# A change to a kernel

A Trainium2 kernel in Tile for eight cores. Each change is traced through the code before it is run; then its result is given, and at the end why.

## The inputs

From the reference program:

~~~python
D_MODEL = 1024
BATCH = 1
SEQ = 128
DEPTH = 2
DEC_BATCH = 1
DEC_SEQ = 512
PAST_LEN = 128
GRID_W = 64
HEAD_DIM = 64
NA_HEADS = 8
NA_WIDTH = NA_HEADS * HEAD_DIM
FNET_GROUPS = 4
FNET_GROUP_DIM = 128
FNET_WIDTH = FNET_GROUPS * FNET_GROUP_DIM
WIN_ROWS = 8
WIN_COLS = 16
D_FF = 2816
N_SUB = 3
N_MOD = 3 * N_SUB
IN_WIDTH = 3 * NA_WIDTH + FNET_WIDTH + 2 * D_MODEL
Q_BLOCK = 128
ATTN_SCALE = HEAD_DIM ** -0.5
ALPHA = (2 * DEPTH) ** 0.25
BETA = (8 * DEPTH) ** -0.25
LN_EPS = 1e-5
NEG_INF = -1e30
kernel_name = 'hybrid_fnet_natten_macaron_deepnorm_step'
_drawn_inputs = setup_float32
def setup_float32(seed: int = 0) -> dict:
    key = jax.random.key(0)
    ks = jax.random.split(key, 20)
    nrm = lambda k_, shape, s: jax.random.normal(k_, shape, jnp.float32) * s
    return {
        'x_prompt': nrm(ks[0], (BATCH, SEQ, D_MODEL), 1.0),
        'x_sample': nrm(ks[1], (DEC_BATCH, DEC_SEQ, D_MODEL), 1.0),
        'cache_k': nrm(ks[2], (DEC_BATCH, DEPTH, NA_HEADS, PAST_LEN, HEAD_DIM), 1.0),
        'cache_v': nrm(ks[3], (DEC_BATCH, DEPTH, NA_HEADS, PAST_LEN, HEAD_DIM), 1.0),
        'c': nrm(ks[4], (DEC_BATCH, D_MODEL), 1.0),
        'c_ctx': nrm(ks[5], (D_MODEL,), 1.0),
        'w_ada': nrm(ks[6], (DEPTH, D_MODEL, N_MOD * D_MODEL), 0.5 * D_MODEL ** -0.5),
        'b_ada': nrm(ks[7], (DEPTH, N_MOD * D_MODEL), 0.01),
        'ln_g': 1.0 + nrm(ks[8], (DEPTH, N_SUB, D_MODEL), 0.01),
        'ln_b': nrm(ks[9], (DEPTH, N_SUB, D_MODEL), 0.01),
        'w_ff1_up': nrm(ks[10], (DEPTH, D_MODEL, 2 * D_FF), D_MODEL ** -0.5),
        'w_ff1_down': nrm(ks[11], (DEPTH, D_FF, D_MODEL), BETA * D_FF ** -0.5),
        'w_in': nrm(ks[12], (DEPTH, D_MODEL, IN_WIDTH), D_MODEL ** -0.5),
        'rpb': nrm(ks[13], (DEPTH, NA_HEADS, 2 * WIN_ROWS - 1, 2 * WIN_COLS - 1), 0.02),
        'w_fourier': nrm(ks[14], (DEPTH, FNET_WIDTH, D_MODEL), BETA * FNET_WIDTH ** -0.5),
        'w_na_out': nrm(ks[15], (DEPTH, NA_WIDTH, D_MODEL), BETA * NA_WIDTH ** -0.5),
        'w_out': nrm(ks[16], (DEPTH, D_MODEL, D_MODEL), BETA * D_MODEL ** -0.5),
        'w_ff2_up': nrm(ks[17], (DEPTH, D_MODEL, 2 * D_FF), D_MODEL ** -0.5),
        'w_ff2_down': nrm(ks[18], (DEPTH, D_FF, D_MODEL), BETA * D_FF ** -0.5),
    }
def setup_float32(seed=0):
    import zlib
    import numpy as np
    out = dict(_drawn_inputs(seed))
    spreads = {}
    factors = {'cache_k': 8.0, 'cache_v': 8.0, 'b_ada': 4.264, 'rpb': 8.0, 'w_na_out': 3.68}
    for name, (base, spread) in spreads.items():
        noise = np.random.default_rng([zlib.crc32(name.encode()), seed]).standard_normal(out[name].shape)
        drawn = base * np.exp(spread * noise) if base else spread * noise
        out[name] = __import__('jax').numpy.asarray(drawn.astype(out[name].dtype))
    for name, factor in factors.items():
        out[name] = (out[name] * factor).astype(out[name].dtype)
    return out
def setup_inputs():
    return {k: jnp.asarray(v).astype(jnp.bfloat16) for k, v in setup_float32(0).items()}
~~~

## The kernel

This version passes the check below. Parts that the changes do not touch are left out, as marked.

~~~python
import numpy as np
import ml_dtypes
import concourse.bass as bass
from concourse import mybir
BF = mybir.dt.bfloat16
F32 = mybir.dt.float32
I32 = mybir.dt.int32
ALU = mybir.AluOpType
AF = mybir.ActivationFunctionType
AX_X = mybir.AxisListType.X
DEPTH, D, KC = 2, 1024, 8
FF, FFC = 2816, 352
FT = [(0, 128), (128, 256), (256, 352)]
TOK = 80
CHUNKS = [(0, 40), (40, 80)]
T = 40
N = 8 * T
# ... lines 18 to 24 stand in the diff
def input_shard_spec():
    return {
        "x_prompt": (None, ALL, None),
        "x_sample": (None, ALL, None),
# ... lines 29 to 34 left out
def _consts():
    bf = ml_dtypes.bfloat16
# ... lines 37 to 40 left out
    c128, s128 = np.cos(a) / np.sqrt(128), np.sin(a) / np.sqrt(128)
    cs = np.zeros((8, 128, 128))
    for r in range(8):
        h = (r % 2) * 64
        cs[r, :, :64] = c128[:, h:h + 64]
        cs[r, :, 64:] = s128[:, h:h + 64]
    c["csmix"] = cs.astype(bf)
# ... lines 48 to 62 stand in the diff
            q = 16 * jq + cl
            c0 = min(max(q - 8, 0), 48)
# ... lines 65 to 71 stand in the diff
    cn = {k: nc.inline_tensor(v, name="k_" + k) for k, v in _consts().items()}
    from contextlib import ExitStack
    with ExitStack() as es:
        E = lambda **kw: es.enter_context(tc.sbuf_pool(**kw))
        cp = E(name="cp", bufs=1)
# ... lines 77 to 80 left out
        sq = E(name="sq", bufs=1)
        ps_mm = es.enter_context(tc.psum_pool(name="psmm", bufs=5))
        ps_tr = es.enter_context(tc.psum_pool(name="pstr", bufs=2))
        ps_st = es.enter_context(tc.psum_pool(name="psst", bufs=1))
        def mm_tile():
            return ps_mm.tile([128, 512], F32, name="mm")
        def tr_tile():
            return ps_tr.tile([128, 1024], BF, name="tr")
# ... lines 89 to 94 left out
        def load(out, in_):
            d = nc.sync.dma_start(out=out, in_=in_)
            if gate_ins[0] is not None:
                tc.add_manual_dep(d.ins, gate_ins[0].ins.name, SYNC, reason="prefetch pacing")
        todo = []
        def pump(us, inst=None):
            if inst is not None:
                gate(inst)
            while todo and us > 0:
                cost, fn = todo.pop(0)
                us -= cost
                fn()
        ident = cp.tile([128, 128], BF, name="ident")
        ones = cp.tile([128, 128], BF, name="ones")
# ... lines 109 to 115 stand in the diff
        nc.scalar.dma_start(out=crow[0:8, :], in_=ins["c_ctx"][:].rearrange("(k p) -> k p", p=128))
        nc.scalar.dma_start(out=crow[8:16, :], in_=ins["c"][0].rearrange("(k p) -> k p", p=128))
        nc.vector.memset(ones[:], 1.0 / D)
        nc.vector.memset(qscale[0:64, :], 0.125)
        nc.vector.memset(qscale[64:128, :], 1.0)
        eps = cp.tile([128, 1], F32, name="eps")
        junk = cp.tile([128, 1], F32, name="junk")
        nc.vector.memset(eps[:], 1e-5)
        def act_set(fn):
            nc.scalar.activation(junk[:], eps[:], fn)
        HALF = (slice(0, 4), slice(4, 8))
        w_ada = ins["w_ada"]
        def load_ada(l, base, per, c0, c1, q):
            t = wa.tile([128, KC, 384], BF, name="ada")
            def go(k0, k1):
                load(t[:, k0:k1, 0:c1 - c0], w_ada[l, 128 * k0:128 * k1, bass.ds(pid * per + (base + c0), c1 - c0)].rearrange("(k p) n -> p k n", p=128))
            for k0, k1 in ((0, 4), (4, 8)):
                q.append((1.2, lambda k0=k0, k1=k1: go(k0, k1)))
# ... lines 134 to 141 stand in the diff
        csmix = cp.tile([128, 128], BF, name="csmix")
        dftp = cp.tile([128, 2, 128], BF, name="dftp")
        dfts = cp.tile([128, 2, 4, 512], BF, name="dfts")
        def load_ff(l, which, q):
            wu, wd = ins["w_ff%d_up" % which], ins["w_ff%d_down" % which]
# ... lines 147 to 149 left out
            def up(t, base, k0, k1):
                load(t[:, k0:k1, :], wu[l, 128 * k0:128 * k1, bass.ds(pid * FFC + base, FFC)].rearrange("(k p) n -> p k n", p=128))
            def down():
                load(d[:, 0:2, :], wd[l, 0:256, :].rearrange("(t p) n -> p t n", p=128))
                load(d[0:96, 2, :], wd[l, 256:352, :])
            q += [(1.1, lambda: up(g, FF, 0, 4)), (1.1, lambda: up(g, FF, 4, 8)), (1.1, lambda: up(a, 0, 0, 4)), (1.1, lambda: up(a, 0, 4, 8)), (2.2, down)]
            return a, g, d
        ff_w = {}
        at_w = {}
# ... lines 159 to 166 stand in the diff
        wo = cp.tile([128, KC, D], BF, name="wo")
        def load_attn(l, q):
            wi = ins["w_in"]
            qv = w1.tile([128, KC, 128], BF, name="wqv")
            k = w1.tile([128, KC, 64], BF, name="wk")
            f = w1.tile([128, KC, 128], BF, name="wf")
            gg = w1.tile([128, KC, 256], BF, name="wgg")
# ... lines 174 to 180 left out
            q += [(.75, lambda: col(qv[:, :, 0:64], 0, 64)), (.75, lambda: col(qv[:, :, 64:128], 1024, 64)), (.75, lambda: col(k[:], 512, 64)),
                  (1.5, lambda: col(f[:], 1536, 128, pid // 2)), (1.6, lambda: col(gg[:], 2048, 256))]
            q += [(1.6, lambda n=n, p0=p0, c0=c0: lnf(n, p0, c0)) for n, p0 in (("w_na_out", 0), ("w_fourier", 64)) for c0 in (0, 4)]
            q += [(1.6, lambda k0=k0: lwo(k0)) for k0 in (0, 2, 4, 6)]
            return dict(qv=qv, k=k, f=f, gg=gg, nf=nf)
        M0 = cp.tile([128, 8, 3, 2], F32, name="M0")
# ... lines 187 to 201 stand in the diff
            inc = cc.remote_dma_broadcast_einops(out_ap, in_ap, remote_sem=s, **pat)
            cc.wait_inc(s, inc, acquire=[acquire])
        AG = dict(repeat="R p f -> S p R f")
        A2A = dict(rearrange="R p S f -> S p R f")
        trx = tr_tile()
# ... lines 207 to 215 stand in the diff
                i = nc.vector.tensor_copy(raw[c][:, ks], xT[:, ks, CHUNKS[c][0]:CHUNKS[c][1]])
                send_u(c, h, raw[c])
            return i
        send_raw(0)
        tr = tr_tile()
        nc.tensor.transpose(tr[:, 72:88], crow[:], ident[0:16, 0:16])
        sc = cp.tile([128, 2, KC], BF, name="sc")
        nc.scalar.activation(sc[:].rearrange("p t k -> p (t k)"), tr[:, 72:88], AF.Silu)
        def ada_mm(pieces):
            pm = mm_tile()
# ... lines 226 to 240 left out
        cols = cp.tile([128, 240], F32, name="cols")
        nc.vector.tensor_copy(cols[:, 0:72], tr[:, 0:72])
        nc.vector.tensor_scalar(cols[:, 8:16], cols[:, 8:16], 1.0, None, ALU.add)
        def late_cols():
            tr = tr_tile()
# ... lines 246 to 269 left out
        def sub_params(l, i, nxt, gate=False):
            P = {}
            if gate:
                P["gate"] = gate_cols(l, i, 0.5)
            ag = sp.tile([128, 2, KC], F32, name="agb")
            nc.vector.tensor_scalar(ag[:, 0], lng(l, i), ALPHA, None, ALU.mult)
            nc.vector.tensor_scalar(ag[:, 1], lnb(l, i), ALPHA, None, ALU.mult)
            P["ag"] = ag
            if nxt:
                nl, ni = nxt
                g2 = sp.tile([128, KC, 2], F32, name="g2s")
                b2 = sp.tile([128, KC, 2], F32, name="b2s")
                scl = modv[nl][:, 3 * ni + 1]
                nc.vector.scalar_tensor_tensor(g2[:], scl, 1.0, lng(l, i).unsqueeze(2).broadcast_to([128, KC, 2]), ALU.add, ALU.mult)
                nc.vector.scalar_tensor_tensor(b2[:], scl, 1.0, lnb(l, i).unsqueeze(2).broadcast_to([128, KC, 2]), ALU.add, ALU.mult)
                nc.vector.tensor_tensor(b2[:], b2[:], modv[nl][:, 3 * ni], ALU.add)
# ... lines 286 to 313 stand in the diff
            a, b = CHUNKS[ch]
            for k in range(KC):
                shift, scale = (modv[0][:, m, k] for m in (0, 1))
                for kind, lo, hi in parts(a, b):
                    v = U[ch][:, k // 4, :, k % 4, lo:hi]
                    if (kind if ch == 0 else k % 2) or k > 4:
                        eng = nc.vector if kind else nc.gpsimd
                        i = eng.tensor_scalar(v, v, scale[:, kind:kind + 1], shift[:, kind:kind + 1], ALU.mult, ALU.add)
                    else:
                        nc.scalar.activation(v, v, AF.Identity, scale=scale[:, kind:kind + 1], bias=shift[:, kind:kind + 1])
            return i
        entry(0)
# ... lines 326 to 332 stand in the diff
            while any(streams):
                for x in streams:
                    if x:
                        x.pop(0)()
        class Norm:
# ... lines 338 to 343 stand in the diff
                if 0 in hs:
                    self.s = sq.tile([128, KC, w], F32, name=f"s{key}")
                    self.st = sp.tile([128, KC, 2, w], BF, name=f"st{w}")
                s, st = self.s, self.st
                for h in hs:
                    ks = HALF[h]
                    self.getp(h, s, self.P, self.a, self.b)
                    nc.scalar.activation(st[:, ks, 1, :], s[:, ks], AF.Square)
                    nc.vector.tensor_copy(st[:, ks, 0, :], s[:, ks])
            def stats(self):
                w = self.w
                pst = self.pst = ps_st.tile([128, 512], F32, name="pst")
                for k in range(KC):
                    nc.tensor.matmul(pst[:, 0:2 * w], lhsT=ones[:], rhs=self.st[:, k].rearrange("p s t -> p (s t)"), start=(k == 0), stop=(k == KC - 1))
            def wide(self, ap, n=KC):
                return ap.unsqueeze(1).broadcast_to([128, n, self.w])
            def center(self, eng, ks):
                P, w, d, u, mean = self.P, self.w, self.d, self.u, self.mean
# ... lines 362 to 367 left out
            def rsq(self, *others):
                key, P, pst, w = self.key, self.P, self.pst, self.w
# ... lines 370 to 395 left out
            def carry(self):
                if self.last is not None:
                    return
                P, w = self.P, self.w
                bt = lambda ap: ap.unsqueeze(2).broadcast_to([128, KC, w])
                x2 = sq.tile([128, KC, w], F32, name="x2")
                nc.gpsimd.tensor_tensor(x2[:], self.d[:], self.wide(self.rstd[:]), ALU.mult)
                nc.gpsimd.tensor_tensor(x2[:], x2[:], bt(P["ag"][:, 0]), ALU.mult)
                nc.gpsimd.tensor_tensor(AXT[:, :, self.a:self.b], x2[:], bt(P["ag"][:, 1]), ALU.add)
            def apply(self):
                key, P, u, w = self.key, self.P, self.u, self.w
                if self.last is None:
                    us = sq.tile([128, KC, w], BF, name=f"us{key}")
                else:
                    us = self.xo = sq.tile([128, KC, w], BF, name=f"xo{w}")
                def fin(eng, ks):
                    if self.last is None:
                        by_kind(eng, self.a, self.b, us[:, ks], u[:, ks], P["b2"][:, ks], ALU.add)
                    else:
                        eng.tensor_tensor(us[:, ks], u[:, ks], lnb(*self.last)[:, ks].unsqueeze(2).broadcast_to([128, 4, w]), ALU.add)
                for eng, ks in zip((nc.vector, nc.gpsimd), HALF):
# ... lines 417 to 426 stand in the diff
                for h, eng in enumerate((nc.scalar.copy, nc.vector.tensor_copy)):
                    tro = tr_tile()
                    for k in range(4):
                        nc.tensor.transpose(tro[0:w, 128 * k:128 * k + 128], xo[:, 4 * h + k, :], ident[:])
                    self.sent = eng(xsf[p0:p0 + w, 512 * h:512 * h + 512], tro[0:w, 0:512])
                xr = XR[p0:p0 + w]
                xchg(xr, xsf[p0:p0 + w, :], xr, **AG)
                def store(after=None):
                    for kind, lo, hi in parts(self.a, self.b):
                        if kind == 0:
                            d = nc.sync.dma_start(out=outs[0][0].rearrange("(r t) d -> t r d", t=16), in_=XR[0:16, :, :])
                        else:
                            c = self.a + lo - 16
                            d = nc.sync.dma_start(out=outs[1][0].rearrange("(r c) d -> c r d", c=64)[c:c + hi - lo], in_=XR[p0 + lo:p0 + hi])
# ... lines 441 to 449 stand in the diff
                self.w, self.cols, self.pe_sum, self.loads = ff_w[l, which], cols, pe_sum, loads
                self.p = {}
                self.h = [sq.tile([128, 3, 8 * (t1 - t0)], BF, name=f"h{c}") for c, (_, t0, t1) in enumerate(cols)]
                self.yr, off = [], [0, 0]
                for i, t0, t1 in cols:
                    n = 32 * (t1 - t0)
                    self.yr.append([YR[i][:, off[i] + h * n:off[i] + h * n + n].rearrange("p (r f) -> p r f", r=8) for h in range(2)])
# ... lines 457 to 462 stand in the diff
            def up_mm(self, ch, t):
                a_w, g_w, _ = self.w
                i, t0, t1 = self.cols[ch]
                f0, f1 = FT[t]
                m, n = f1 - f0, 8 * (t1 - t0)
                self.p[ch, t] = mm_tile(), mm_tile()
                for pt, w in zip(self.p[ch, t], (g_w, a_w)):
                    for k in range(KC):
                        nc.tensor.matmul(pt[0:m, 0:n], lhsT=w[:, k, f0:f1], rhs=U[i][:, k // 4, :, k % 4, t0:t1], start=(k == 0), stop=(k == KC - 1))
            def up_ew(self, ch, t):
                m, n = FT[t][1] - FT[t][0], 8 * self.norm[ch].w
                pg, pa = self.p[ch, t]
                sg = sp.tile([128, N], F32, name="sg")
                nc.scalar.activation(sg[0:m, 0:n], pg[0:m, 0:n], AF.Silu)
                def one():
                    i = nc.vector.tensor_tensor(self.h[ch][0:m, t, :], sg[0:m, 0:n], pa[0:m, 0:n], ALU.mult)
                    if t < 2 and ch < 2:
                        pump(self.loads[ch][t], i)
                return [one]
            def down(self, ch, n0, n1):
# ... lines 483 to 492 left out
                for n in range(n0, n1):
                    src = pys[n - n0][:, 0:8 * w].rearrange("p (r t) -> p r t", t=w)
# ... lines 495 to 502 left out
            def reduce(self, ch, h, s, P, a, b):
                yr, n = self.yr[ch][h], 4 * self.norm[ch].w
                if ch in self.pe_sum:
                    py = mm_tile()
# ... lines 507 to 518 left out
        def ffn_head(f, prev=None, late=None):
# ... lines 520 to 529 left out
            else:
                weave(f.up_ew(0, 0))
            f.up(0, 1)
            if prev:
                prev.stats()
                prev.rsq()
# ... lines 536 to 542 stand in the diff
            P = None if mid else params()
            if mid:
                mid()
            p = f.norm[0]
            f.up_mm(1, 0)
            p.gather(P, hs=(0,))
            weave(f.up_ew(1, 0))
            p.gather(hs=(1,))
            f.up_mm(1, 1)
            if not P:
                P = params()
                p.P = P
            p.stats()
            p.rsq(f.up_ew(1, 1))
# ... lines 557 to 569 stand in the diff
                self.l, self.W = l, at_w[l]
                self.qv = w1.tile([128, 640], BF, name="qv")
                self.kT = w1.tile([64, 640], BF, name="kT")
                self.fT = w1.tile([128, 640], BF, name="fT")
                self.oys = [sq.tile([128, 8, T], BF, name=f"oys{c}") for c in range(2)]
                self.gs = [sq.tile([128, 8, 2, T], BF, name=f"gs{c}") for c in range(2)]
                self.norm = [Norm(c, *CHUNKS[c], lambda *z, c=c: self.residual(c, *z)) for c in range(2)]
                self.pw = [[], []]
# ... lines 578 to 607 stand in the diff
                l, qv, kT = self.l, self.qv, self.kT
                tr = tr_tile()
                nc.tensor.transpose(tr[:, 0:64], qv[64:128, 0:128], ident[64:128, 64:128])
                trk = tr_tile()
                nc.tensor.transpose(trk[:, 0:64], kT[:, 0:128], ident[0:64, 0:64])
                kv = self.kv = sp.tile([128, 2, 64], BF, name="kv")
                nc.vector.tensor_copy(kv[:, 1], tr[:, 0:64])
                nc.vector.tensor_copy(kv[:, 0], trk[:, 0:64])
                xchg(KVR[l][:], kv[:].rearrange("p a b -> p (a b)"), KVR[l][:], **AG)
            def kv_out(self):
# ... lines 618 to 631 stand in the diff
                if j < 0:
                    nk = 128
                    nc.tensor.matmul(pS[:, 0:128], lhsT=qv[0:64, 0:128], rhs=kT[:, 0:128], start=True, stop=True)
                else:
# ... lines 636 to 642 stand in the diff
                pS, nk = self.S[j]
                nm = sq.tile([128, 1], F32, name=f"nm{j}")
                nc.vector.tensor_reduce(nm[:], pS[:, 0:nk], AX_X, ALU.max, negate=True)
                pr = sq.tile([128, 384], BF, name=f"pr{j}")
                sm = sq.tile([128, 1], F32, name=f"sm{j}")
                nc.scalar.activation(pr[:, 0:nk], pS[:, 0:nk], AF.Exp, bias=nm[:], accum_out=sm[:])
                self.S[j] = pr, sm, nk
            def soft_b(self, j):
                pr, sm, nk = self.S[j]
                ri = sq.tile([128, 1], F32, name=f"ri{j}")
                nc.vector.reciprocal(ri[:], sm[:])
                pump(1.1 if j > 1 else 0, nc.vector.tensor_scalar(pr[:, 0:nk], pr[:, 0:nk], ri[:], None, ALU.mult))
                self.S[j] = pr, nk
            def value(self, j):
                l = self.l
                pr, nk = self.S[j]
                tr = tr_tile()
                for t in range(nk // 128):
                    nc.tensor.transpose(tr[:, 128 * t:128 * t + 128], pr[:, 128 * t:128 * t + 128], ident[:])
                pT = sp.tile([128, 384], BF, name="pT")
                nc.vector.tensor_copy(pT[:, 0:nk], tr[:, 0:nk])
                self.S[j] = pT, nk
            def pv(self, j):
# ... lines 666 to 680 left out
                else:
                    c0 = 16 * j - 24
                    nc.scalar.copy(oys[1][0:64, :, c0:c0 + 16], o3)
            def mix_prompt(self):
                pm2 = mm_tile()
                fm = self.fmp = sq.tile([128, 128], BF, name="fmp")
                nc.tensor.matmul(pm2[:, 0:128], lhsT=self.fT[:, 0:128], rhs=csmix[:], start=True, stop=True)
                nc.vector.tensor_copy(fm[:], pm2[:, 0:128])
            def dft_prompt(self):
                py2 = mm_tile()
# ... lines 691 to 704 stand in the diff
                    for s in range(2):
                        nc.tensor.matmul(py[64:128, 0:n], lhsT=fm[:, t, 64 * s:64 * s + 64],
                                         rhs=dfts[:, s, t, :].rearrange("p (r c) -> p r c", c=64)[:, :, c0:c1],
                                         start=(t == 0 and s == 0), stop=(t == 3 and s == 1))
                p3 = py[64:128, 0:n].rearrange("p (r c) -> p r c", c=c1 - c0)
                nc.vector.tensor_copy(self.oys[ch][64:128, :, T - (c1 - c0):T], p3)
            def send_o(self, ch):
                xchg(OR[ch][:], self.oys[ch][:], OR[ch][:], **A2A)
            def branches(self, ch):
# ... lines 714 to 716 left out
                view = lambda pt: pt[:, 0:4 * T].rearrange("p (k t) -> p k t", k=4)
                for h, ks in enumerate(HALF):
                    pb, pa = mm_tile(), mm_tile()
# ... lines 720 to 738 left out
            def residual(self, ch, h, s, P, a, b):
                ks = HALF[h]
                by_kind(nc.vector, a, b, s[:, ks], self.pw[ch][h], P["gate"][:, ks], ALU.mult)
                nc.vector.tensor_tensor(s[:, ks], s[:, ks], AXT[:, ks, a:b], ALU.add)
        def attn_main(A, prev, params):
            A.qkvf(0, "qv")
# ... lines 745 to 795 stand in the diff
            A.gate_ew(1, 0)
            A.soft_b(2)
            A.soft_b(3)
            A.gate_ew(1, 1)
            act_set(AF.Sqrt)
            A.out(0)
# ... lines 802 to 807 stand in the diff
            n0.stats()
            A.pv(2)
            A.pv(3)
            A.send_o(1)
            n0.rsq()
            n0.apply()
# ... lines 814 to 818 left out
        def ffn_last(f, params, prev, late):
# ... lines 820 to 823 left out
            P = params()
# ... lines 825 to 829 left out
            n[0].stats()
            f.up_mm(2, 0)
            n[0].rsq(f.up_ew(2, 0))
            f.up(2, 1)
            n[0].apply()
            f.up(2, 2)
# ... lines 836 to 844 stand in the diff
            n[2].gather(P)
            store1 = n[1].flush()
            n[2].stats()
            n[2].rsq()
            n[2].apply()
# ... lines 850 to 864 stand in the diff
        todo += wo_late
        def mods1():
            late_cols()
            ada_send(*ada_mm(ada1), M1, "1")
# ... lines 869 to 879 stand in the diff
        f = FFN(0, 2)
        def mods2():
            ada_send(*ada_mm(ada2), M2, "2")
        def params2():
            fin_mods(1, 0, 9, M2)
# ... lines 885 to 894 stand in the diff
~~~

## The check

Each version is built for the chip and then run in the instruction-level simulator with its race detector on. The run must end, and the outputs must be finite and agree with the reference within bounds. A version can fail by a data race, a semaphore race, a deadlock, NaN or inf, wrong values, a read of memory that it has not written, or a refusal by the build. The simulator fills memory that was never written with NaN and refuses most reads of bytes that still belong to an earlier tile. Tile gives a tile its slot at its first write; tiles of one tag take their slots in the order in which the code first writes them, while other ready work may be reordered; a deadlock over slots is found when the kernel is built.

## Change 1, to the kernel above

~~~diff
--- before.py
+++ after.py
@@ -18,7 +18,8 @@
 ALPHA = (2 * DEPTH) ** 0.25
 WS = [0, 8, 24, 32]
 JT = [0, 1, 1, 2]
-OFFS = [15, 7, -1]
+OFFS = [0, -8, -16]
+PAD, RW = 16, 272
 NEG = -1e30
 ALL = ("core_a", "core_b", "hbm")
 GROUPS = [list(range(8))]
@@ -48,15 +49,9 @@
     c["dftp"] = np.stack([c128, -s128]).astype(bf)
     j = np.arange(512)
     a = 2 * np.pi * np.outer(j, j) / 512
-    c["dfts"] = (np.stack([np.cos(a), -np.sin(a)]) / np.sqrt(512)).astype(bf)
-    g = np.zeros((2, 124, 63, 8), np.float32)
-    for kt in range(2):
-        for rr in range(4):
-            for dc in range(31):
-                for m in range(63):
-                    if dc == 46 - m:
-                        g[kt, rr * 31 + dc, m, 7 - (kt * 4 + rr)] = 1.0
-    c["onehot"] = g.astype(bf)
+    d = np.stack([np.cos(a), -np.sin(a)]) / np.sqrt(512)
+    c["dfts"] = d.reshape(2, 8, 4, 16, 512).transpose(0, 2, 3, 1, 4).reshape(2, 512, 512).astype(bf)
+    c["flip"] = np.eye(128, dtype=np.float32)[::-1].astype(bf)
     mask = np.zeros((16, 8, 3, 32, 8), np.float32)
     for t, (jq, ws) in enumerate([(0, 0), (1, 8), (3, 32)]):
         for cl in range(16):
@@ -65,7 +60,7 @@
             for kl in range(32):
                 if not (c0 <= ws + kl < c0 + 16):
                     mask[cl, :, t, kl, :] = NEG
-    c["mask"] = mask.reshape(128, 3, 32, 8).astype(bf)
+    c["mask"] = mask.reshape(128, 3, 32, 8)[::-1].astype(bf)
     return c
 def kernel(tc, ins, outs):
     nc = tc.nc
@@ -109,7 +104,8 @@
         qscale = cp.tile([128, 1], F32, name="qscale")
         crow = cp.tile([16, 128], BF, name="crow")
         rows0 = cp.tile([72, 128], BF, name="rows0")
-        xrow = cp.tile([TOK, D], BF, name="xrow")
+        xsf = cp.tile([112, D], BF, name="xsf")
+        xrow = xsf[0:TOK]
         nc.scalar.dma_start(out=xrow[16:80, :], in_=ins["x_sample"][0])
         nc.scalar.dma_start(out=xrow[0:16, :], in_=ins["x_prompt"][0])
         nc.scalar.dma_start(out=ident[:], in_=cn["ident"][:])
@@ -134,8 +130,11 @@
             return t
         rows1 = cp.tile([72, 128], BF, name="rows1")
         rowsl = cp.tile([96, 128], BF, name="rowsl")
-        rp = cp.tile([16, 248], BF, name="rp")
-        ohot = cp.tile([124, 2, 63, 8], BF, name="ohot")
+        rpad = cp.tile([2, 512], BF, name="rpad")
+        nc.vector.memset(rpad[:], 0.0)
+        rbuf = nc.dram_tensor("rpb_padded", [2, 512], BF)
+        bx = cp.tile([128, DEPTH, RW], BF, name="bx")
+        flip = cp.tile([128, 128], BF, name="flip")
         maskt = cp.tile([128, 3, 32, 8], BF, name="maskt")
         kctx = cp.tile([128, DEPTH, 64], BF, name="kctx")
         vctx = cp.tile([128, DEPTH, 64], BF, name="vctx")
@@ -159,8 +158,8 @@
         ada0 = load_ada(0, 0, 384, 0, 384, todo)
         ff_w[0, 1] = load_ff(0, 1, todo)
         pump(3)
+        load(rpad[:, PAD:PAD + 465], ins["rpb"][:].rearrange("l h a b -> (l h) (a b)"))
         load(rows0[:], ins["b_ada"][0].rearrange("(r p) -> r p", p=128))
-        rpb_ap = ins["rpb"][:]
         late = [(.1, lambda: load(rowsl[0:48, :], ins["ln_g"][:].rearrange("l i (k p) -> (l i k) p", p=128))),
                 (.1, lambda: load(rowsl[48:96, :], ins["ln_b"][:].rearrange("l i (k p) -> (l i k) p", p=128))),
                 (.1, lambda: load(rows1[:], ins["b_ada"][1].rearrange("(r p) -> r p", p=128)))]
@@ -187,15 +186,16 @@
         M1 = cp.tile([128, 8, 6, 2], F32, name="M1")
         M2 = cp.tile([128, 8, 9, 2], F32, name="M2")
         U = [cp.tile([128, 2, 8, 4, T], BF, name=f"U{c}") for c in range(2)]
+        UA = cp.tile([128, 2, 8, 4, 24], BF, name="UA")
+        UB = cp.tile([128, 2, 8, 4, 16], BF, name="UB")
         YR = [cp.tile([128, 16 * N // 2], BF, name=f"YR{c}") for c in range(2)]
         OR = [cp.tile([128, 8, T], BF, name=f"OR{c}") for c in range(2)]
         GR = [cp.tile([128, 8, 2, T], BF, name=f"GR{c}") for c in range(2)]
         XR = wo
         KVR = [cp.tile([128, 8, 128], BF, name="KVR")] * 2
-        shared = [M0, M1, M2, *U, *YR, *OR, *GR, XR, KVR[0]]
-        xsf = cp.tile([112, D], BF, name="xsf")
+        shared = [M0, M1, M2, *U, UA, UB, *YR, *OR, *GR, XR, KVR[0]]
         AXT = cp.tile([128, KC, TOK], F32, name="AXT")
-        cc = es.enter_context(tc.collective(replica_groups=GROUPS, shared_outs=[t[:] for t in shared], sems=64))
+        cc = es.enter_context(tc.collective(replica_groups=GROUPS, shared_outs=[t[:] for t in shared], sems=72))
         sem_it = iter(cc.sems)
         def xchg(out_ap, in_ap, acquire, **pat):
             s = next(sem_it)
@@ -207,9 +207,9 @@
         xT = trx[:, 0:KC * TOK].rearrange("p (k t) -> p k t", k=KC)
         for k in range(KC):
             nc.tensor.transpose(xT[:, k, :], xrow[:, 128 * k:128 * k + 128], ident[0:80, 0:80])
-        raw = [cp.tile([128, KC, T], BF, name=f"raw{c}") for c in range(2)]
+        raw = [sq.tile([128, KC, T], BF, name=f"us{c}") for c in range(2)]
         def send_u(ch, h, us):
-            dst = U[ch][:, h]
+            dst = (ch if not isinstance(ch, int) else U[ch])[:, h]
             xchg(dst.rearrange("p r k t -> p r (k t)"), us[:, HALF[h]].rearrange("p k t -> p (k t)"), dst, **AG)
         def send_raw(c):
             for h, ks in enumerate(HALF):
@@ -286,28 +286,19 @@
                 P["g2"] = g2
                 P["b2"] = b2
             return P
-        r2 = cp.tile([124, 2, 16], BF, name="r2")
-        def bias_prep():
+        def bias_rows():
+            for l in range(DEPTH):
+                load(bx[:, l, :], bass.AP(tensor=rbuf[:].tensor, offset=512 * l, ap=[[1, 16], [31, 8], [1, RW]]))
+        def bias_add():
+            for l in range(DEPTH):
+                for jt in range(3):
+                    row = bx[:, l, PAD + OFFS[jt]:]
+                    nc.gpsimd.tensor_tensor(bias[:, l, jt], bass.AP(tensor=row.tensor, offset=row.offset, ap=[row.ap[0], [1, 32], [31, 8]]), maskt[:, jt], ALU.add)
+        def cached_keys():
             tr = tr_tile()
             for l in range(DEPTH):
                 nc.tensor.transpose(tr[0:64, 128 * l:128 * l + 128], kctx[:, l, :], ident[:])
-            for kt in range(2):
-                nc.tensor.transpose(tr[0:124, 256 + 16 * kt:272 + 16 * kt], rp[:, 124 * kt:124 * kt + 124], ident[0:16, 0:16])
             nc.vector.tensor_copy(kcT[:], tr[0:64, 0:256].rearrange("p (l j) -> p l j", l=2))
-            nc.vector.tensor_copy(r2[:], tr[0:124, 256:288].rearrange("p (t n) -> p t n", t=2))
-        def bias_mm(jt):
-            pb = mm_tile()
-            for kl in range(32):
-                m0 = 46 - kl - OFFS[jt]
-                for kt in range(2):
-                    nc.tensor.matmul(pb[:, 16 * kl:16 * kl + 16], lhsT=ohot[:, kt, m0:m0 + 16, :].rearrange("p m r -> p (m r)"), rhs=r2[:, kt, :],
-                                     start=(kt == 0), stop=(kt == 1))
-            def finish():
-                for l in range(DEPTH):
-                    src = pb[:].rearrange("p (kl l kr) -> p l kl kr", l=2, kr=8)[:, l]
-                    i = nc.vector.tensor_tensor(bias[:, l, jt], src, maskt[:, jt], ALU.add)
-                pump(1.6, i)
-            return finish
         bias = cp.tile([128, DEPTH, 3, 32, 8], BF, name="bias")
         fin_mods(0, 0, 3, M0)
         def entry(ch):
@@ -326,7 +317,7 @@
         pump(9, send_raw(1))
         nc.scalar.mul(AXT[:], xT, ALPHA)
         ada1 = [(load_ada(0, 3072, 768, 384 * i, 384 * i + 384, todo), 3) for i in range(2)]
-        todo += late
+        todo += late + [(.1, lambda: load(rbuf[:], rpad[:])), (.6, lambda: load(maskt[:], cn["mask"][:]))]
         kcT = cp.tile([64, DEPTH, 128], BF, name="kcT")
         def weave(*streams):
             streams = [list(x) for x in streams]
@@ -338,6 +329,7 @@
             def __init__(self, key, a, b, getp, last=None):
                 self.key, self.a, self.b, self.w, self.getp, self.last, self.P = key, a, b, b - a, getp, last, None
                 self.fast = False
+                self.dst = U[min(key, 1)]
             def gather(self, P=None, hs=(0, 1)):
                 key, w = self.key, self.w
                 self.P = P or self.P
@@ -417,10 +409,10 @@
                     eng.tensor_tensor(u[:, ks], u[:, ks], self.wide(self.rstd[:], 4), ALU.mult)
                 fin(nc.vector, HALF[0])
                 if self.last is None:
-                    send_u(key, 0, us)
+                    send_u(self.dst, 0, us)
                 fin(nc.gpsimd, HALF[1])
                 if self.last is None:
-                    send_u(key, 1, us)
+                    send_u(self.dst, 1, us)
             def flush(self):
                 key, w, xo = self.key, self.w, self.xo
                 p0 = (0, 64, 96)[key]
@@ -441,9 +433,10 @@
                         if after is not None:
                             tc.add_manual_dep(d.ins, after.ins.name, SYNC, reason="behind the last exchange")
                 return store
-        def proj(pt, w, u, m):
+        def proj(pt, w, u, m, o=0):
+            n = 8 * u.shape[-1]
             for k in range(KC):
-                nc.tensor.matmul(pt[0:m, 0:N], lhsT=w[:, k, :], rhs=u[:, k // 4, :, k % 4, :], start=(k == 0), stop=(k == KC - 1))
+                nc.tensor.matmul(pt[0:m, o:o + n], lhsT=w[:, k, :], rhs=u[:, k // 4, :, k % 4, :], start=(k == 0), stop=(k == KC - 1))
         class FFN:
             def __init__(self, l, which, last=None, cols=((0, 0, T), (1, 0, T)), pe_sum=(), loads=((3.2, 3.2), (3.2, 3.2))):
                 self.gt = gate_cols(l, 2 * (which - 1), 0.5)
@@ -457,6 +450,8 @@
                     off[i] += 2 * n
                 self.norm = [Norm(c, CHUNKS[i][0] + t0, CHUNKS[i][0] + t1, lambda *z, c=c: self.reduce(c, *z), last)
                              for c, (i, t0, t1) in enumerate(cols)]
+                if len(cols) == 3 and last is None:
+                    self.norm[1].dst, self.norm[2].dst = UA, UB
             def up(self, ch, t):
                 self.up_mm(ch, t)
                 weave(self.up_ew(ch, t))
@@ -536,7 +531,7 @@
                 prev.apply()
                 prev.carry()
             f.up(0, 2)
-        def ffn_main(f, params, prev=None, mid=None, late=None, fast=False):
+        def ffn_main(f, params, prev=None, late=None, mid=None):
             ffn_head(f, prev, late)
             f.down(0, 0, 4)
             f.down(0, 4, 8)
@@ -557,13 +552,48 @@
             p.apply()
             p.carry()
             f.up(1, 2)
-            if fast:
-                act_set(AF.Sqrt)
             f.down(1, 0, 4)
             f.down(1, 4, 8)
             f.norm[1].P = P
-            f.norm[1].fast = fast
-        rview = lambda t, p0, p1: t[p0:p1, 128:640].rearrange("p (r c) -> p r c", c=64)
+        def ffn_three(f, params, prev=None, late=None, mid=None, aside=None):
+            ffn_head(f, prev, late)
+            f.down(0, 0, 4)
+            f.down(0, 4, 8)
+            P = None if mid else params()
+            if mid:
+                mid()
+            n = f.norm
+            f.up_mm(1, 0)
+            n[0].gather(P, hs=(0,))
+            weave(f.up_ew(1, 0))
+            n[0].gather(hs=(1,))
+            f.up(1, 1)
+            f.up(1, 2)
+            if not P:
+                P = params()
+                n[0].P = P
+            n[0].stats()
+            f.down(1, 0, 4)
+            n[0].rsq()
+            n[0].apply()
+            n[0].carry()
+            f.down(1, 4, 8)
+            if aside:
+                aside()
+            f.up(2, 0)
+            f.up(2, 1)
+            f.up(2, 2)
+            n[1].gather(P)
+            f.down(2, 0, 4)
+            n[1].stats()
+            f.down(2, 4, 8)
+            act_set(AF.Sqrt)
+            n[1].fast = n[2].fast = True
+            n[1].rsq()
+            n[1].apply()
+            n[1].carry()
+            n[2].P = P
+        PIECES = ((U[0], 0, 24), (UA, 24, 48), (UB, 48, 64))
         cview = lambda t, p0, p1: t[p0:p1, 128:640].rearrange("p (c r) -> p r c", r=8)
         class Attn:
             def __init__(self, l):
@@ -578,30 +608,41 @@
                 self.pg = {}
                 self.mg = [sq.tile([128, KC, T], BF, name=f"mg{c}") for c in range(2)]
                 self.S = {}
-            def qkvf(self, ch, which):
+                self.vv = sq.tile([128, 8, 64], BF, name="vv")
+                self.fm = sq.tile([128, 4, 128], BF, name="fm")
+            def qkvf(self, c, which):
+                u, c0, c1 = PIECES[c]
                 src = mm_tile()
                 m = 64 if which == "k" else 128
-                proj(src, self.W[which], U[ch], m)
-                s3 = src[0:m, 0:N].rearrange("p (r t) -> p r t", t=T)
+                proj(src, self.W[which], u, m)
+                s3 = src[0:m, 0:8 * u.shape[-1]].rearrange("p (r t) -> p r t", r=8)
                 dst = dict(qv=self.qv, k=self.kT, f=self.fT)[which]
-                view = rview if which == "f" else cview
                 fn = dict(qv=lambda o, s: nc.vector.tensor_scalar(o, s, qscale[:], None, ALU.mult),
                           k=lambda o, s: nc.vector.tensor_copy(o, s), f=lambda o, s: nc.scalar.copy(o, s))[which]
-                if ch == 0:
+                if c == 0:
                     fn(dst[0:m, 0:128].rearrange("p (r t) -> p r t", t=16), s3[:, :, 0:16])
-                    i = fn(view(dst, 0, m)[:, :, 0:24], s3[:, :, 16:40])
-                    if which == "k":
-                        pump(4.3, i)
-                else:
-                    pump(1.6, fn(view(dst, 0, m)[:, :, 24:64], s3))
+                    s3 = s3[:, :, 16:40]
+                i = fn(cview(dst, 0, m)[:, :, c0:c1], s3)
+                if c == 0 and which == "k":
+                    pump(4.3, i)
+                elif c == 2:
+                    pump(3.2, i)
             def gate_mm(self, ch, i_, st=False):
                 pg = self.pg[ch, i_] = ps_st.tile([128, 512], F32, name="pst") if st else mm_tile()
-                proj(pg, self.W["gg"][:, :, 128 * i_:128 * i_ + 128], U[ch], 128)
+                w = self.W["gg"][:, :, 128 * i_:128 * i_ + 128]
+                if ch == 0:
+                    proj(pg, w, U[0], 128)
+                else:
+                    proj(pg, w, UA, 128)
+                    proj(pg, w, UB, 128, o=192)
             def gate_ew(self, ch, i_):
                 pg = self.pg[ch, i_]
                 g = sp.tile([128, N], F32, name="sg")
                 nc.scalar.activation(g[:], pg[:, 0:N], AF.Tanh, scale=0.5)
-                pump(1.6, nc.vector.tensor_scalar(self.gs[ch][:, :, i_, :], g[:].rearrange("p (r t) -> p r t", t=T), 1.0, None, ALU.add))
+                for t0, t1 in ((0, T),) if ch == 0 else ((0, 24), (24, T)):
+                    i = nc.vector.tensor_scalar(self.gs[ch][:, :, i_, t0:t1], g[:, 8 * t0:8 * t1].rearrange("p (r t) -> p r t", r=8), 1.0, None, ALU.add)
+                if ch == 1:
+                    pump(1.6, i)
                 if i_ == 1:
                     xchg(GR[ch][:].rearrange("p r g t -> p r (g t)"), self.gs[ch][:].rearrange("p r g t -> p r (g t)"), GR[ch][:], **A2A)
             def kv_prompt(self):
@@ -618,14 +659,13 @@
                 l = self.l
                 nc.sync.dma_start(out=outs[2][0, l].rearrange("h t d -> t h d"), in_=KVR[l][:, :, 0:64])
                 nc.sync.dma_start(out=outs[3][0, l].rearrange("h t d -> t h d"), in_=KVR[l][:, :, 64:128])
-            def v_sample(self):
+            def v_sample(self, j0, j1):
                 tr = tr_tile()
-                for j in range(4):
+                for j in range(j0, j1):
                     for hh in range(2):
-                        o = 64 * (2 * j + hh)
+                        o = 64 * (2 * (j - j0) + hh)
                         nc.tensor.transpose(tr[:, o:o + 64], self.qv[64:128, 128 + 8 * WS[j] + 128 * hh:256 + 8 * WS[j] + 128 * hh], ident[64:128, 64:128])
-                vv = self.vv = sq.tile([128, 8, 64], BF, name="vv")
-                nc.vector.tensor_copy(vv[:], tr[:, 0:512].rearrange("p (a b) -> p a b", b=64))
+                nc.vector.tensor_copy(self.vv[:, 2 * j0:2 * j1], tr[:, 0:128 * (j1 - j0)].rearrange("p (a b) -> p a b", b=64))
             def score(self, j):
                 l, qv, kT = self.l, self.qv, self.kT
                 pS = mm_tile()
@@ -636,7 +676,7 @@
                     nk = 384
                     q = qv[0:64, 128 + 128 * j:256 + 128 * j]
                     nc.tensor.matmul(pS[:, 0:256], lhsT=q, rhs=kT[:, 128 + 8 * WS[j]:384 + 8 * WS[j]], start=True, stop=False)
-                    nc.tensor.matmul(pS[:, 0:256], lhsT=ident[:], rhs=bias[:, l, JT[j]].rearrange("p a b -> p (a b)"), start=False, stop=True)
+                    nc.tensor.matmul(pS[:, 0:256], lhsT=flip[:], rhs=bias[:, l, JT[j]].rearrange("p a b -> p (a b)"), start=False, stop=True)
                     nc.tensor.matmul(pS[:, 256:384], lhsT=q, rhs=kcT[:, l, :], start=True, stop=True)
                 self.S[j] = pS, nk
             def soft_a(self, j):
@@ -691,14 +731,13 @@
                 for s in range(2):
                     nc.tensor.matmul(py2[64:128, 0:128], lhsT=self.fmp[:, 64 * s:64 * s + 64], rhs=dftp[:, s, :], start=(s == 0), stop=(s == 1))
                 nc.vector.tensor_copy(self.oys[0][64:128, :, 0:16], py2[64:128, 0:128].rearrange("p (r t) -> p r t", t=16))
-            def mix_sample(self):
+            def mix_sample(self, t0, t1):
                 pm = mm_tile()
-                fm = self.fm = sq.tile([128, 4, 128], BF, name="fm")
-                for t in range(4):
+                for t in range(t0, t1):
                     nc.tensor.matmul(pm[:, 128 * t:128 * t + 128], lhsT=self.fT[:, 128 + 128 * t:256 + 128 * t], rhs=csmix[:], start=True, stop=True)
-                nc.scalar.copy(fm[:], pm[:].rearrange("p (a b) -> p a b", a=4))
-            def dft_sample(self, ch):
-                py, fm = mm_tile(), self.fm
+                nc.scalar.copy(self.fm[:, t0:t1], pm[:, 128 * t0:128 * t1].rearrange("p (a b) -> p a b", b=128))
+            def dft_sample(self, ch, st=False):
+                py, fm = ps_st.tile([128, 512], F32, name="pst") if st else mm_tile(), self.fm
                 c0, c1 = ((0, 24), (24, 64))[ch]
                 n = 8 * (c1 - c0)
                 for t in range(4):
@@ -745,51 +784,49 @@
             A.qkvf(0, "k")
             A.qkvf(0, "f")
             if A.l == 0:
-                bias_prep()
+                cached_keys()
             prev.gather()
             A.gate_mm(0, 0)
             prev.stats()
-            A.gate_mm(0, 1)
             prev.rsq()
             prev.apply()
-            A.gate_ew(0, 0)
-            A.gate_ew(0, 1)
+            A.qkvf(1, "qv")
+            A.qkvf(1, "k")
             A.score(-1)
             A.kv_prompt()
             A.mix_prompt()
+            A.gate_ew(0, 0)
             A.soft_a(-1)
             prev.carry()
-            fin = [bias_mm(0), bias_mm(1)] if A.l == 0 else []
-            A.soft_b(-1)
-            for fn in fin:
-                fn()
-            A.qkvf(1, "qv")
-            A.qkvf(1, "k")
-            A.dft_prompt()
-            A.value(-1)
             A.score(0)
             A.soft_a(0)
-            A.pv(-1)
             A.qkvf(1, "f")
             A.score(1)
             A.soft_a(1)
-            A.v_sample()
-            A.mix_sample()
+            A.v_sample(0, 2)
+            A.soft_b(-1)
+            A.dft_prompt()
+            A.value(-1)
+            A.gate_mm(0, 1)
             A.soft_b(0)
             A.soft_b(1)
-            A.score(2)
-            if A.l == 0:
-                bias_mm(2)()
-            A.score(3)
+            A.qkvf(2, "f")
+            A.pv(-1)
             A.value(0)
             A.value(1)
-            A.dft_sample(0)
+            A.gate_ew(0, 1)
+            A.mix_sample(0, 4)
             A.pv(0)
             A.pv(1)
+            A.qkvf(2, "qv")
+            A.dft_sample(0)
             A.send_o(0)
+            A.qkvf(2, "k")
+            A.score(2)
+            A.soft_a(2)
+            A.score(3)
+            A.soft_a(3)
             A.gate_mm(1, 0, st=True)
-            A.soft_a(2)
-            A.soft_a(3)
             P = params()
             A.branches(0)
             A.gate_mm(1, 1)
@@ -802,6 +839,7 @@
             n0 = A.norm[0]
             n0.fast = True
             n0.gather(P)
+            A.v_sample(2, 4)
             A.value(2)
             A.value(3)
             A.dft_sample(1)
@@ -836,9 +874,9 @@
             f.down(2, 0, 4)
             f.down(2, 4, 8)
             n[0].flush()()
-            act_set(AF.Sqrt)
             n[1].fast = n[2].fast = True
             n[1].gather(P)
+            act_set(AF.Sqrt)
             n[1].stats()
             n[1].rsq()
             n[1].apply()
@@ -850,15 +888,14 @@
             store2 = n[2].flush()
             store1(n[2].sent)
             store2()
+        todo.append((.5, bias_rows))
         at_w[0] = load_attn(0, todo)
         wo_late = todo[-8:]
         del todo[-8:]
         todo += [(.2, lambda: load(csmix[:], cn["csmix"][bass.ds(pid, 1)].rearrange("o p n -> (o p) n"))),
                  (.4, lambda: load(dftp[:], cn["dftp"][:].rearrange("s p n -> p s n"))),
-                 (.1, lambda: load(rp[:], bass.AP(tensor=rpb_ap.tensor, offset=rpb_ap.offset, ap=[[465, 2], [31, 8], [1, 248]]))),
-                 (.7, lambda: load(ohot[:], cn["onehot"][:].rearrange("t p m r -> p t m r"))),
+                 (.2, lambda: load(flip[:], cn["flip"][:])),
                  (.2, lambda: load(kctx[:], ins["cache_k"][0, :, 0].rearrange("l j d -> j l d"))),
-                 (.6, lambda: load(maskt[:], cn["mask"][:])),
                  (.2, lambda: load(vctx[:], ins["cache_v"][0, :, 0].rearrange("l j d -> j l d"))),
                  (1.6, lambda: load(dfts[:, 0], cn["dfts"][0].rearrange("(t p) n -> p t n", p=128))),
                  (1.6, lambda: load(dfts[:, 1], cn["dfts"][1].rearrange("(t p) n -> p t n", p=128)))]
@@ -869,11 +906,11 @@
         def params0():
             fin_mods(0, 3, 9, M1)
             return sub_params(0, 0, (0, 1))
-        f = FFN(0, 1, pe_sum=(1,), loads=((5.2, 0), (4.5, 4)))
-        ffn_main(f, params0, mid=mods1, late=lambda: entry(1), fast=True)
+        f = FFN(0, 1, cols=((0, 0, T), (1, 0, 24), (1, 24, T)), pe_sum=(1, 2), loads=((5.2, 0), (4.5, 4)))
+        ffn_three(f, params0, mid=mods1, late=lambda: entry(1), aside=bias_add)
         ff_w[0, 2] = load_ff(0, 2, todo)
         A = Attn(0)
-        attn_main(A, f.norm[1], lambda: sub_params(0, 1, (0, 2), True))
+        attn_main(A, f.norm[2], lambda: sub_params(0, 1, (0, 2), True))
         ada2 = [(load_ada(1, 0, 1152, 384 * i, 384 * i + 384, todo), 3) for i in range(3)]
         ff_w[1, 1] = load_ff(1, 1, todo)
         at_w[1] = load_attn(1, todo)
@@ -885,10 +922,10 @@
             return sub_params(0, 2, (1, 0))
         ffn_main(f, params2, prev=A.norm[1], mid=mods2, late=lambda: A.out(1))
         prev = f.norm[1]
-        f = FFN(1, 1, pe_sum=(1,))
-        ffn_main(f, lambda: sub_params(1, 0, (1, 1)), prev=prev, fast=True)
+        f = FFN(1, 1, cols=((0, 0, T), (1, 0, 24), (1, 24, T)), pe_sum=(1, 2))
+        ffn_three(f, lambda: sub_params(1, 0, (1, 1)), prev=prev)
         ff_w[1, 2] = load_ff(1, 2, todo)
         A = Attn(1)
-        attn_main(A, f.norm[1], lambda: sub_params(1, 1, (1, 2), True))
+        attn_main(A, f.norm[2], lambda: sub_params(1, 1, (1, 2), True))
         f = FFN(1, 2, last=(1, 2), cols=((0, 0, T), (1, 0, 24), (1, 24, T)), pe_sum=(0, 1, 2))
         ffn_last(f, lambda: sub_params(1, 2, None), A.norm[1], lambda: A.out(1))
~~~

### Trace

1. Hunks in order.
- Constants: OFFS becomes `[0, -8, -16]`, PAD and RW are new, `onehot` goes, `dfts` rows are permuted, `flip` is new, `mask` is reversed on its partition axis.
- Buffers: xrow becomes a view of xsf; rp, ohot and r2 go; rpad, DRAM rbuf, bx, flip, UA and UB arrive; sems goes from 64 to 72; raw takes sq tags us0/us1.
- Bias: `bias_mm` (PE) becomes `bias_rows` (DMA) plus `bias_add` (GpSimd).
- Norm gets `dst`; `proj` gets an offset; `ffn_three` is new.
- Attn works in three pieces (0-24, 24-48, 48-64); `v_sample` and `mix_sample` take ranges; `attn_main` is reordered.
- The todo list changes, and both first FFNs get three column groups.

2. Bias index. `ap=[[1, 16], [31, 8], [1, RW]]` gives partition 8a+b the row starting at a+31b. The reversed mask puts query 8cl+r at partition 127-(8cl+r), so a=15-cl and b=7-r. The add reads x = 16+OFFS+kl+31kr. Subtracting PAD leaves OFFS+15-cl+kl+31(kr-r+7). The column offset must be 15+WS+kl-16j-cl: WS-16j is 0, -8, -8, -16 for j=0..3, which equals OFFS through JT. The largest x is 16+31+217=264, below 272; the largest DRAM index is 15+217+271=503, below 512. `lhsT=flip[:]` reverses the partitions back. The index closes in value.

3. Are the bytes of bx all finite? `nc.vector.memset(rpad[:], 0.0)` covers 512 columns and the load fills 16:481. Out-of-window entries read their own row, a neighbouring row or zero, then receive -1e30. The operands of the `nc.gpsimd.tensor_tensor` are all SBUF, dim 0 steps one partition, and [32,8] shapes match. Legal.

4. Is rbuf ordered? `load(rbuf[:], rpad[:])` and `bias_rows` are both on nc.sync. The Trainium skill's DMA page says that two DMAs on one queue are not ordered, and that the completion semaphore must be waited on. rbuf is an `nc.dram_tensor`, so the order rests on the dependency tracking seeing both accesses. Both name the same tensor (`tensor=rbuf[:].tensor`) and the ranges overlap. Tracking of a raw DRAM tensor is not shown in the printed lines; this stays a residual risk.

5. Does the pump issue each load before its first reader? After `pump(3)` and `pump(9, ...)` the first list is empty. Then come ada1 4.8, three late loads .3, rbuf .1, mask .6, bias_rows .5, five attn loads 5.35, csmix .2, dftp .4, flip .2, kctx .2, vctx .2, dfts 1.6+1.6, and eight of 1.6.
- up_ew(0,0) with 5.2: ada1, the late rows and rbuf go out, before `mods1`.
- up_ew(0,1) with 0: none.
- up_ew(1,0) with 4.5: mask, bias_rows, qv twice, k, f.
- up_ew(1,1) with 4: gg, csmix, dftp, flip, kctx, vctx, dfts 0.
`aside()` runs later, so bx and maskt are written by then.
In Attn(0), qkvf(0,"k") with 4.3 issues dfts 1 and two nf loads. qkvf(2,"f") issues the other two, qkvf(2,"qv") and qkvf(2,"k") issue the four wo loads. `branches(0)` and `out(0)` follow. The five ff(0,2) loads go out under gate_ew(1,0) (2), soft_b(2), soft_b(3) (1 each) and gate_ew(1,1) (1).

6. Second layer. FFN(0,2) issues ada2 in its first two pumps (3+3), then ff(1,1) in 3+2. FFN(1,1) pumps 3.2 four times: 4, 2, 2, 2 items, leaving three wo loads. qkvf(0,"k") issues those. ff(1,2) goes out in qkvf(2,"f") and qkvf(2,"qv"). Everything precedes its reader.

7. dfts order. fT now uses `cview`, position 8c+r. The reshape (r,t,cl) transposed to (t,cl,r) gives row 128t+8cl+r, the same position. The output columns keep (r c). Consistent.

8. Do scores read unwritten columns? score(0) and score(1) need keys 0..40 and queries 0..32; pieces 0 and 1 of qv and k supply 0..48 before. score(2) and score(3) need keys to 64, after qkvf(2,"qv") and qkvf(2,"k"). v_sample(0,2) reaches qv column 128+64+256=448, column 40. v_sample(2,4) fills vv[4:8] from tr[0:256], before value(2). mix_sample(0,4) follows qkvf(2,"f"). No hole.

9. Gates on chunk 1. `proj(pg, w, UA, 128)` fills 0:192 and `o=192` fills 192:320. The second start clears the bank's bits, not data, by the Trainium skill's PSUM page, and the first group is finished by then. gate_ew reads 0:192 for t 0..24 and 192:320 for 24..40. Matches.

10. Slots. psmm has 5. In attn_main gate_mm(0,0) is held across qkvf(1,·) and score(-1), mix_prompt adds one: at most three live. gate_mm(0,1) is held across soft_b, qkvf(2,"f") and pv: one plus transients. pst (1 slot): prev.stats is read by prev.rsq before gate_mm(1,0,st=True), and gate_ew(1,0) reads it before n0.stats. In ffn_three, stats and rsq straddle only a down with mm tiles; up_mm(1,0)'s two mm tiles are read before the next up. The body of `down` is partly left out. pT: at most two live, values 0 and 1. No cycle shows.

11. Semaphores. Each first FFN adds one column group: two YR exchanges and two U sends, eight over both layers. 64 rises by 8 to 72, so `next(sem_it)` cannot run out if it did not before.

12. Can a remote core overwrite UA, UB or U while they are read here? The next UA write is in FFN(1,1), n[1].apply. Its sender has passed `branches(1)` of Attn(0), which needs this core's GR[1] and OR[1], computed from UA and UB. U[1] is rewritten by Attn norm 1, after others needed this core's up(2) results through YR. U[0]'s last reader gate_mm(0,1) feeds GR[0], which n0 needs. The YR[1] slices end at 1536+1024=2560, the tile's width, and their reads feed the UA and UB sends that everyone awaits. Ordered causally.

13. raw under us0/us1: only send_u reads it in the printed lines, and n[0].apply writes us0 much later. xrow as xsf[0:80] is written fully by the two DMAs; flush writes xsf only at the end.

14. Parameters. ffn_main's changed argument order meets only keyword calls. n[2].P is set before Attn's `prev.gather()`, and prev.carry comes before `params()`, so the agb, g2s and b2s tiles are done with. AXT columns 40..64 and 64..80 are carried by n[1] and n[2] before residual(1). Any other use of `rview` would stand in left-out lines.

15. Space: added 1088+256+1024+3072+2048+256 = 7744 bytes; removed 2048+2016+496+1280+64 = 5904. Growth is 1840 bytes; the total cannot be formed.

16. Weighing. No certain fault appears. The riskiest new access is `bias_rows` reading rbuf after the DMA write; it is closed by both accesses naming the one tensor rbuf, provided DRAM is tracked. If it were not, a data race would come first. Next would be space. The forecast is a pass.

Verdict before the run: it passes the check (chance of passing: 79 in 100).

### Result

The version passed the check.

## Why change 1 passed

A near version read memory that it had not written, or went out of bounds:

~~~text
concourse.bass_interp.WorkerFailure: Worker process crashed during simulation: 1 (exit code 1), 2 (exit code 1), 3 (exit code 1), 4 (exit code 1), 5 (exit code 1), 6 (exit code 1), 7 (exit code 1), 8 (exit code 1)
Worker 1 raised RuntimeError: Attempt to read data for sbuf tensor bx_146 (id: 17) accessed memory that's uninitialized
(The other workers' errors are in this exception's `raised`, and on stderr.)
~~~

From that version to this one:

~~~diff
--- before.py
+++ after.py
@@ -556,5 +556,5 @@
             f.down(1, 4, 8)
             f.norm[1].P = P
-        def ffn_three(f, params, prev=None, late=None, mid=None):
+        def ffn_three(f, params, prev=None, late=None, mid=None, aside=None):
             ffn_head(f, prev, late)
             f.down(0, 0, 4)
@@ -579,4 +579,6 @@
             n[0].carry()
             f.down(1, 4, 8)
+            if aside:
+                aside()
             f.up(2, 0)
             f.up(2, 1)
@@ -902,10 +904,9 @@
             late_cols()
             ada_send(*ada_mm(ada1), M1, "1")
-            bias_add()
         def params0():
             fin_mods(0, 3, 9, M1)
             return sub_params(0, 0, (0, 1))
         f = FFN(0, 1, cols=((0, 0, T), (1, 0, 24), (1, 24, T)), pe_sum=(1, 2), loads=((5.2, 0), (4.5, 4)))
-        ffn_three(f, params0, mid=mods1, late=lambda: entry(1))
+        ffn_three(f, params0, mid=mods1, late=lambda: entry(1), aside=bias_add)
         ff_w[0, 2] = load_ff(0, 2, todo)
         A = Attn(0)
~~~

The place most easily broken is the order in which `bias_rows` and `bias_add` are issued. `bx` has one writer, the load in `bias_rows`. That load sits in `todo` and is issued only when a pump reaches it.

The queue then holds ada1 4.8, late rows .3, rbuf .1, mask .6, `bias_rows` .5. `f.up_ew(0, 0)` pumps 5.2, which ends about at rbuf; `up_ew(0, 1)` pumps 0. The 4.5 of `f.up_ew(1, 0)` is what brings out mask and `bias_rows`.

The near version called `bias_add()` at the end of `mods1`. `ffn_three` runs that as `mid()`, after `f.down(0, 4, 8)` and before `f.up_ew(1, 0)`. The `nc.gpsimd.tensor_tensor` over `bx` was thus written into the program before any write of `bx`, so no dependency could make it wait. The message says just that: a read of `bx_146` "that's uninitialized".

Here `aside()` stands after `f.down(1, 4, 8)`, behind the load in code order, so the read is ordered after it. The rule, a dependency that Tile draws by itself between two accesses of one tile runs, in straight code such as this, only to an access that the code has already issued, follows from the code and the message.

The trace in hindsight. Step 5 decided it: it put rbuf before `mods1`, and mask and `bias_rows` at `up_ew(1,0)`, then closed with "aside() runs later". Its pump counts and those of step 6 recount correctly, as do the bytes of step 15 (7744, 5904, 1840).

Step 16 ranked the rbuf order above this placement as the riskiest access. The pass settles step 4's doubt for the checker: no race on rbuf was reported. It also settles the space doubt of step 15.

Step 11's two YR exchanges per group, and step 10's `down` body, rested on left-out lines. What a chip does was not run.

To carry over. When loads are issued from a paced queue, add up the costs to find which pump issues each one, and check that every moved reader, here `bias_add`, comes after that pump in code order.
